# A change to a kernel

A Trainium2 kernel in raw Bass. Each change is traced through the code before it is run; then its result is given, and at the end why.

## The inputs

From the reference program:

~~~python
D_MODEL = 1024
BATCH = 1
SEQ = 128
DEPTH = 1
DEC_BATCH = 1
DEC_SEQ = 2048
PAST_LEN = 256
GRID_W = 64
CHUNK = 128
D_A = 1024
H_A = 4
DH_A = D_A // H_A
D_B = 1024
G_B = 4
DG_B = D_B // G_B
N_IF = 2 * 2 * H_A
N_IN = 5 * D_A + N_IF + 3 * D_B + 2 * D_MODEL
EPS = 1e-6
kernel_name = "hybrid_mlstm_gmlp_diffusion_step"
_drawn_inputs = setup_inputs
def setup_inputs(seed: int = 0) -> dict:
    key = jax.random.key(seed)
    ks = jax.random.split(key, 20)
    nrm = lambda k, shape, s: jax.random.normal(k, shape, jnp.float32) * s
    f_bias = jnp.linspace(3.0, 6.0, H_A, dtype=jnp.float32)
    b_if = jnp.stack([nrm(ks[9], (DEPTH, 2, H_A), 0.1),
                      f_bias + nrm(ks[10], (DEPTH, 2, H_A), 0.1)], axis=2)
    return {
        "x_prompt": nrm(ks[0], (BATCH, SEQ, D_MODEL), 1.0),
        "x_sample": nrm(ks[1], (DEC_BATCH, DEC_SEQ, D_MODEL), 1.0),
        "c": nrm(ks[2], (DEC_BATCH, D_MODEL), 1.0),
        "state_C": nrm(ks[3], (DEC_BATCH, DEPTH, 2, H_A, DH_A, DH_A), 0.5),
        "state_n": nrm(ks[4], (DEC_BATCH, DEPTH, 2, H_A, DH_A), 0.5),
        "state_m": nrm(ks[5], (DEC_BATCH, DEPTH, 2, H_A), 1.0),
        "c_ctx": nrm(ks[6], (D_MODEL,), 1.0),
        "norm_g": 1.0 + nrm(ks[7], (DEPTH, D_MODEL), 0.02),
        "w_ada": nrm(ks[8], (DEPTH, D_MODEL, 3 * D_MODEL), 0.5 * D_MODEL ** -0.5),
        "b_ada": nrm(ks[11], (DEPTH, 3 * D_MODEL), 0.02),
        "w_in": nrm(ks[12], (DEPTH, D_MODEL, N_IN), D_MODEL ** -0.5),
        "b_if": b_if,
        "g_sgu": 1.0 + nrm(ks[13], (DEPTH, D_B), 0.02),
        "w_s": nrm(ks[14], (DEPTH, G_B, CHUNK, CHUNK), CHUNK ** -0.5),
        "b_s": 1.0 + nrm(ks[15], (DEPTH, G_B, CHUNK), 0.1),
        "w_proj_a": nrm(ks[16], (DEPTH, D_A, D_MODEL), D_A ** -0.5),
        "w_proj_b": nrm(ks[17], (DEPTH, D_B, D_MODEL), D_B ** -0.5),
        "w_out": nrm(ks[18], (DEPTH, D_MODEL, D_MODEL), D_MODEL ** -0.5),
        "norm_f": 1.0 + nrm(ks[19], (D_MODEL,), 0.02),
    }
def setup_inputs(seed=0):
    import zlib
    import numpy as np
    out = dict(_drawn_inputs(seed))
    spreads = {}
    factors = {'state_C': 8.0,
     'state_n': 4.378,
     'state_m': 6.591,
     'g_sgu': 8.0,
     'b_s': 4.942,
     'norm_f': 2.84}
    for name, (base, spread) in spreads.items():
        noise = np.random.default_rng([zlib.crc32(name.encode()), seed]).standard_normal(out[name].shape)
        drawn = base * np.exp(spread * noise) if base else spread * noise
        out[name] = __import__('jax').numpy.asarray(drawn.astype(out[name].dtype))
    for name, factor in factors.items():
        out[name] = (out[name] * factor).astype(out[name].dtype)
    return out
~~~

## The kernel

This version passes the check below. Parts that the changes do not touch are left out, as marked.

~~~python
from contextlib import ExitStack
import concourse.bass as bass
from concourse import mybir
F32 = mybir.dt.float32
F32R = mybir.dt.float32r
ALU = mybir.AluOpType
ACT = mybir.ActivationFunctionType
P = 128
D = 1024
KT = D // P
H = 4
DH = D // H
HT = DH // P
N_IF = 2 * 2 * H
CTX = 1
LAT = 16
NC = CTX + LAT
# ... lines 18 to 22 left out
DE = DH + 1
# ... lines 24 to 26 left out
def wait(eng, sem, value):
    if not (isinstance(value, int) and value <= 0):
        eng.wait_ge(sem, value)
passed = []
def wait_alone(eng, sem, value):
    if not isinstance(value, int):
        eng.wait_ge(sem, value)
        eng.sem_inc(passed[-1], 1)
    elif value > 0:
        eng.wait_ge(sem, value)
def build(nc, x_prompt, x_sample, c, state_C, state_n, state_m, c_ctx, norm_g, w_ada, b_ada, w_in, b_if,
# ... lines 38 to 41 left out
    def sem(name, software_dma=False):
        if software_dma:
            return top.enter_context(nc.semaphore(name))
        made = nc.semaphore(name)
        held.append((made, made.__enter__()))
        return held[-1][1]
# ... lines 48 to 50 left out
            def _(pool):
                for _, s in held:
                    pool.sem_clear(s)
        while held:
            held.pop()[0].__exit__(None, None, None)
    def sb(stack, name, shape, dt=F32):
        return stack.enter_context(nc.sbuf_tensor(name, shape, dt))
    def ps(stack, name, shape):
        return stack.enter_context(nc.psum_tensor(name, shape, F32))
    def dram(name, shape):
        return nc.dram_tensor(name, shape, F32, kind="Internal").ap()
    w_in2 = w_in[0]
    qT_d, kT_d, gateA_d, u_d, sga_d, sgb_d, m_d = (
        dram(n, [KT, P, TOK]) for n in
        ("qT_d", "kT_d", "gateA_d", "u_d", "sga_d", "sgb_d", "m_d"))
    v_d = dram("v_d", [TOK, D])
# ... lines 67 to 69 left out
    r_d = dram("r_d", [2 * H, TOK])
    sp_d = dram("sp_d", [2 * H, NC])
    gate_d = dram("gate_d", [2, D])
    with top:
        passed.append(top.enter_context(nc.semaphore("passed")))
        ident = sb(top, "ident", [P, P])
        mask = sb(top, "mask", [P, 2, P])
        modT = sb(top, "modT", [P, 3 * KT, 2])
        modA = sb(top, "modA", [P, KT, 2])
        with ExitStack() as st:
# ... lines 80 to 95 left out
            GRP = 4
# ... lines 97 to 132 left out
                def _(act):
                    act.wait_ge(c_loaded, 64)
                    nc.scalar.activation(csig[:, :, :], cT[:, :, :], ACT.Sigmoid).then_inc(sig_done, 1)
# ... lines 136 to 172 left out
        cols = sb(top, "cols", [P, NC, 6 * H])
        spb = sb(top, "spb", [P, 2 * H, NC])
# ... lines 175 to 177 left out
            ysp = sb(st, "ysp", [P, 2, KT, TOK], F32R)
# ... lines 179 to 199 left out
    hi_done = [sem(f"n_hi_done{s}") for s in range(2)]
    lo_done = [sem(f"n_lo_done{s}") for s in range(2)]
    with ExitStack() as st:
        xt = sb(st, "n_xt", [P, 2, D])
# ... lines 204 to 214 left out
            def _(sp):
                def step(s, n, c, stream, t0):
                    wait_alone(sp, turned[s], n)
                    src = x_prompt[0] if c is None else x_sample[0][bass.ds(c * P, P), :]
                    sp.dma_start(xt[:, s, :], src).then_inc(x_loaded[s], 16)
                chunks(sp, step)
            @block.gpsimd
            def _(pool):
                def step(s, n, c, stream, t0):
                    pool.wait_ge(var_done[s], n + 1)
                    nc.gpsimd.tensor_tensor(ss[:, s, 2:3], ss[:, s, 1:2], ss[:, s, 3:4], ALU.pow).then_inc(rstd_done[s], 1)
                nc.gpsimd.memset(ss[:, :, 3:4], -0.5).then_inc(half_made, 1)
                pool.wait_ge(half_made, 1)
                chunks(pool, step)
            @block.scalar
            def _(act):
                def step(s, n, c, stream, t0):
                    act.wait_ge(x_loaded[s], (n + 1) * 16)
                    nc.scalar.activation(sq[:, :], xt[:, s, :], ACT.Square, accum_out=ss[:, s, 0:1]).then_inc(sq_done[s], 1)
                    act.wait_ge(mod_add[s], n + 1)
                    nc.scalar.activation(hsp[:, 0, :, bass.ds(t0, P)], hx[:, s, :, :], ACT.Copy).then_inc(hi_done[s], 1)
                chunks(act, step)
# ... lines 237 to 255 left out
            def _(pe):
                def step(s, n, c, stream, t0):
                    pe.wait_ge(scaled[s], n + 1)
                    wait(pe, mod_mul[s], n)
                    for k in range(KT):
                        last = nc.tensor.transpose(pt[s][:, k, :], xt[:, s, k * P:(k + 1) * P], ident[:, :])
                    last.then_inc(turned[s], 1)
                chunks(pe, step)
NP = 4
SETS = 2
class Phase:
    def __init__(self, kind, w, cols, outs, gain=None, add=False):
        self.kind, self.w, self.cols, self.outs, self.gain, self.add = kind, w, cols, outs, gain, add
        self.iters = {"if": 1, "nat": H, "mg": KT // (2 * SETS)}.get(kind, KT // SETS)
        blocks = (NC + 1) // 2 if kind == "nat" else NB
        self.last = blocks - 1
# ... lines 272 to 287 left out
    def __init__(self, base, per):
        self.base, self.per = base, per
    def at(self, i, more=0):
        return self.base + more + (self.per * i if self.per else 0)
class Step:
    def __init__(self, e, b, p, done, ready, sig, part, stored):
        self.e, self.b, self.p = e, b, p
        self.done, self.ready, self.sig, self.part, self.stored = done, ready, sig, part, stored
def plan(phases):
    names = ("done", "ready", "sig", "part", "stored")
    base = {n: [0] * NP for n in names}
# ... lines 299 to 304 left out
        per = {n: [sum(adds(n, b) for _, b in ph.steps if b % NP == p) for p in range(NP)] for n in names}
# ... lines 306 to 319 left out
def streamed_products(nc, sem, sb, ps, tag, res, phases):
    planned, stored_total = plan(phases)
    raw_loaded = sem(f"{tag}_raw_loaded")
# ... lines 323 to 328 left out
    part = [sem(f"{tag}_part{p}") for p in range(NP)]
    stored = [sem(f"{tag}_stored{p}", software_dma=True) for p in range(NP)]
    starts_with_if = phases[0].kind == "if"
    with ExitStack() as st:
        raw = sb(st, f"{tag}_raw", [P, KT, 2 * P])
# ... lines 334 to 336 left out
        def walk(eng, body):
            for ph, steps, used in planned:
                if ph.iters == 1:
                    for s in steps:
                        body(ph, s, 0, used)
                else:
                    with eng.Fori(0, ph.iters) as i:
                        for s in steps:
                            body(ph, s, i, used)
# ... lines 346 to 359 left out
        with nc.Block() as block:
            @block.sync
            def _(sp):
                def load(n, columns):
                    wait_alone(sp, w_all_lo, n)
                    for h, src in enumerate(columns):
                        sp.dma_start(raw[:, :, h * P:(h + 1) * P],
                                     src.rearrange("(k p) n -> p k n", p=P)).then_inc(raw_loaded, 16)
# ... lines 368 to 462 left out
            def _(pe):
                def body(ph, s, i, used):
# ... lines 465 to 468 left out
                    for h in range(1 if ph.kind == "if" else 2):
                        if ph.kind == "nat" and 2 * s.b + h >= NC:
                            continue
                        for k in range(KT):
                            for j, (wp, rp) in enumerate(((1, 0), (0, 1), (0, 0))):
# ... lines 474 to 478 left out
                                else:
                                    t0, width = BLOCKS[s.b]
                                    last = nc.tensor.matmul(bank[s.p][h][:, 0:width],
# ... lines 482 to 510 left out
def gate_phase(nc, sem, sb, ps, if_d, b_if, state_m, cols_d, r_d, sp_d, new_m, ident, cols, spb):
    loaded = sem("g_loaded")
# ... lines 513 to 515 left out
    back = sem("g_back")
# ... lines 517 to 519 left out
    with ExitStack() as st:
# ... lines 521 to 529 left out
        bias = sb(st, "g_bias", [H, 2, 2])
# ... lines 531 to 538 left out
        with nc.Block() as block:
            @block.gpsimd
            def _(pool):
                nc.gpsimd.memset(keep[:, :, :, :], 1.0).then_inc(const_rows, 1)
                pool.wait_ge(const_rows, 1)
                nc.gpsimd.memset(keep[:, 0, :, 0:1], 0.0).then_inc(const_rows, 1)
                nc.gpsimd.memset(keep[:, 1, :, P - 1:P], 0.0).then_inc(const_rows, 1)
# ... lines 546 to 569 left out
            def _(pe):
                pe.wait_ge(back, 32)
                for c in range(NC):
                    if c >= 2:
                        pe.wait_ge(taken, c - 1)
                    nc.tensor.transpose(pt[c % 2][:, :], rows[:, c * P:(c + 1) * P],
                                        ident[0:6 * H, 0:6 * H]).then_inc(turned, 1)
# ... lines 577 to 591 left out
            def _(dve):
                dve.wait_ge(const_rows, 3)
                for d in range(2):
# ... lines 595 to 599 left out
                    lat, ctx = slice(CTX * P, TOK), slice(0, CTX * P)
# ... lines 601 to 635 left out
def sgu_phase(nc, sem, sb, ps, vb_d, u_d, w_s, b_s, g_sgu, ident, ysp):
# ... lines 637 to 640 left out
    v_loaded, u_loaded, sq_done, var_done, rstd_done, v_scaled, mixed, mix_read, biased, gated, hi_done, lo_done = (
        two(n) for n in ("v_loaded", "u_loaded", "sq_done", "var_done", "rstd_done", "v_scaled", "mixed",
                         "mix_read", "biased", "gated", "hi_done", "lo_done"))
    with ExitStack() as st:
# ... lines 645 to 648 left out
        vt = sb(st, "s_vt", [P, 2, D])
# ... lines 650 to 652 left out
        yt = sb(st, "s_yt", [P, 2, KT, P])
# ... lines 654 to 660 left out
        with nc.Block() as block:
            @block.sync
            def _(sp):
# ... lines 664 to 668 left out
                def step(s, n, c):
# ... lines 670 to 672 left out
                    sp.dma_start(ut[:, s, :, :], u_d[:, :, bass.ds(c * P, P)].rearrange("k p t -> p k t")
# ... lines 674 to 676 left out
            def _(pool):
                def step(s, n, c):
                    wait_alone(pool, var_done[s], n + 1)
                    nc.gpsimd.tensor_tensor(ss[:, s, 2:3], ss[:, s, 1:2], ss[:, s, 3:4], ALU.pow).then_inc(rstd_done[s], 1)
                nc.gpsimd.memset(ss[:, :, 3:4], -0.5).then_inc(half_made, 1)
                pool.wait_ge(half_made, 1)
                chunks(pool, step)
            @block.scalar
            def _(act):
                def step(s, n, c):
                    act.wait_ge(v_loaded[s], 16 * n + 16)
                    nc.scalar.activation(sq[:, :], vt[:, s, :], ACT.Square, accum_out=ss[:, s, 0:1]).then_inc(sq_done[s], 1)
                    act.wait_ge(rstd_done[s], n + 1)
                    nc.scalar.activation(vt[:, s, :], vt[:, s, :], ACT.Copy, scale=ss[:, s, 2:3]).then_inc(v_scaled[s], 1)
                    act.wait_ge(gated[s], n + 1)
                    nc.scalar.activation(ysp[:, 0, :, bass.ds(c * P, P)], yt[:, s, :, :], ACT.Copy).then_inc(hi_done[s], 1)
                chunks(act, step)
            @block.tensor
            def _(pe):
                pe.wait_ge(const_loaded, 48)
                for g in range(H):
                    last = nc.tensor.transpose(pw[:, g, :], ws[:, g, :], ident[:, :])
                last.then_inc(w_turned, 1)
                pe.wait_ge(w_taken, 1)
                def step(s, n, c):
                    pe.wait_ge(v_scaled[s], n + 1)
                    wait(pe, mix_read[s], n)
                    for k in range(KT):
                        last = nc.tensor.matmul(pm[s][:, k, :], vt[:, s, k * P:(k + 1) * P], wsT[:, k // HT, :],
                                                start=True, stop=True)
                    last.then_inc(mixed[s], 1)
                chunks(pe, step)
            @block.vector
            def _(dve):
                dve.wait_ge(w_turned, 1)
                nc.vector.tensor_copy(wsT[:, :, :], pw[:, :, :]).then_inc(w_taken, 1)
                def step(s, n, c):
                    dve.wait_ge(sq_done[s], n + 1)
                    nc.vector.tensor_scalar(ss[:, s, 1:2], ss[:, s, 0:1], 1.0 / D, EPS, ALU.mult, ALU.add).then_inc(var_done[s], 1)
                    dve.wait_ge(mixed[s], n + 1)
                    wait(dve, lo_done[s], n)
                    for k in range(KT):
                        last = nc.vector.scalar_tensor_tensor(out=yt[:, s, k, :], in0=pm[s][:, k, :], scalar=gcol[:, k:k + 1],
                                                              in1=bsb[:, k // HT, :], op0=ALU.mult, op1=ALU.add)
                    last.then_inc(mix_read[s], 1)
                    dve.wait_ge(mix_read[s], n + 1)
                    dve.wait_ge(u_loaded[s], 16 * n + 16)
                    nc.vector.tensor_tensor(yt[:, s, :, :], yt[:, s, :, :], ut[:, s, :, :], ALU.mult).then_inc(gated[s], 1)
                    dve.wait_ge(hi_done[s], n + 1)
                    nc.vector.tensor_tensor(ysp[:, 1, :, bass.ds(c * P, P)], yt[:, s, :, :],
                                            ysp[:, 0, :, bass.ds(c * P, P)].bitcast(F32), ALU.subtract).then_inc(lo_done[s], 1)
                chunks(dve, step)
def mlstm_phase(nc, sem, sb, ps, qT_d, kT_d, v_d, gate_d, r_d, state_C, state_n, new_C, new_n,
                ident, mask, cols, spb, ysp):
# ... lines 731 to 749 stand in the diff
        kt = sb(st, "m_kt", [P, 2, SL, HT, P])
        vt = sb(st, "m_vt", [P, 2, SL, DE])
        rt = sb(st, "m_rt", [P, 2, SL, P])
        gt = sb(st, "m_gt", [P, 2, HT, P])
        pr = sb(st, "m_pr", [P, 2, P])
# ... lines 755 to 882 stand in the diff
                    elif w.ctx:
                        pe.wait_ge(ctx_c_taken, 2 * w.h + 1)
                    elif d == 0:
                        pe.wait_ge(ctx_c_taken, 2 * w.h + 2)
                        wait(pe, c_updated[1], w.l)
                    else:
                        pe.wait_ge(c_updated[0], w.l + 1)
                    for a in range(HT):
                        if w.ctx:
                            nc.tensor.matmul(pc[:, a, 0:DH], vt[:, d, s, a * P:(a + 1) * P], ke[:, d, :], start=True, stop=True)
                            last = nc.tensor.matmul(pc[:, a, DH:DE], ke[:, d, a * P:(a + 1) * P], vt[:, d, s, DH:DE],
                                                    start=True, stop=True)
                        else:
# ... lines 896 to 927 stand in the diff
                            wait(dve, ctx_stored, 64 * w.h)
                        else:
# ... lines 930 to 1025 stand in the diff
        return [sem(f"o_{name}{s}") for s in range(2)]
    half_made = sem("o_half_made")
    w_loaded, w_hi, w_lo, const_loaded = two("w_loaded"), sem("o_w_hi"), sem("o_w_lo"), sem("o_const")
    m_loaded, x_loaded, m_hi, m_lo, prod, gated, added, sq_done, var_done, rstd_done, out_done = (
        two(n) for n in ("m_loaded", "x_loaded", "m_hi", "m_lo", "prod", "gated", "added", "sq_done",
                         "var_done", "rstd_done", "out_done"))
    stored = [sem(f"o_stored{s}", software_dma=True) for s in range(2)]
    with ExitStack() as st:
        raw = sb(st, "o_raw", [P, 2, D])
        wsp = sb(st, "o_wsp", [P, 2, KT, D], F32R)
        mt = sb(st, "o_mt", [P, 2, KT, P])
        msp = sb(st, "o_msp", [P, 2, 2, KT, P], F32R)
        xt = sb(st, "o_xt", [P, 2, D])
        yt = sb(st, "o_yt", [P, 2, D])
        ot = sb(st, "o_ot", [P, 2, D])
        sq = sb(st, "o_sq", [P, D])
        ss = sb(st, "o_ss", [P, 2, 4])
        gb = sb(st, "o_gb", [P, 2, D])
        nf = sb(st, "o_nf", [P, D])
        pp = [ps(st, f"o_pp{s}", [P, 2, 512]) for s in range(2)]
        def chunks(eng, step):
            step(0, 0, 0, 0, None)
            with eng.Fori(0, LAT // 2) as i:
                step(1, i, 2 * i + 1, 1, 2 * i)
                step(0, i + 1, 2 * i + 2, 1, 2 * i + 1)
        with nc.Block() as block:
            @block.sync
            def _(sp):
                for k in range(KT):
                    if k >= 2:
                        sp.wait_ge(w_lo, k - 1)
                    sp.dma_start(raw[:, k % 2, :], w_out[k * P:(k + 1) * P, :]).then_inc(w_loaded[k % 2], 16)
                sp.dma_start(gb[:, :, :], gate_d.rearrange("(a j) n -> a j n", a=1).broadcast_to([P, 2, D])).then_inc(const_loaded, 16)
                sp.dma_start(nf[:, :], norm_f.rearrange("(a n) -> a n", a=1).broadcast_to([P, D])).then_inc(const_loaded, 16)
                def step(s, n, c, j, lat):
                    wait_alone(sp, m_lo[s], n)
                    sp.dma_start(mt[:, s, :, :], m_d[:, :, bass.ds(c * P, P)].rearrange("k p t -> p k t")).then_inc(m_loaded[s], 16)
                    wait_alone(sp, added[s], n)
                    sp.dma_start(xt[:, s, :], x_prompt[0] if lat is None else x_sample[0][bass.ds(lat * P, P), :]
# ... lines 1065 to 1067 left out
            def _(pool):
                def step(s, n, c, j, lat):
# ... lines 1070 to 1072 left out
                    pool.dma_start(y_prompt[0] if lat is None else y_sample[0][bass.ds(lat * P, P), :], ot[:, s, :]
# ... lines 1074 to 1077 left out
                pool.wait_ge(stored[0], 16 * (LAT // 2 + 1))
                pool.wait_ge(stored[1], 16 * (LAT // 2))
# ... lines 1080 to 1099 left out
            def _(pe):
                pe.wait_ge(w_lo, KT)
                def step(s, n, c, j, lat):
                    pe.wait_ge(m_lo[s], n + 1)
                    wait(pe, gated[s], n)
                    for half in range(2):
                        for k in range(KT):
                            for q, (mp, wp) in enumerate(((1, 0), (0, 1), (0, 0))):
                                last = nc.tensor.matmul(pp[s][:, half, :], msp[:, s, mp, k, :],
# ... lines 1109 to 1151 left out
def kernel(**inputs):
# ... lines 1153 to 1156 left out
    arrays, args = {}, []
    for name in _INS:
        a = _np.ascontiguousarray(inputs[name])
        arrays[f"in_{name}"] = a
        args.append(nc.dram_tensor(f"in_{name}", a.shape, mybir.dt.from_np(a.dtype), kind="ExternalInput").ap())
    for i, shape in enumerate(_OUTS):
        args.append(nc.dram_tensor(f"out_{i}", shape, F32, kind="ExternalOutput").ap())
# ... lines 1164 to 1166 left out
~~~

## The check

Each version is built for the chip and then run in the instruction-level simulator with its race detector on. The run must end, and the outputs must be finite and agree with the reference within bounds. A version can fail by a data race, a semaphore race, a deadlock, NaN or inf, wrong values, a read of memory that it has not written, or a refusal by the build. The simulator fills memory that was never written with NaN and refuses most reads of bytes that still belong to an earlier tile.

## Change 1, to the kernel above

~~~diff
--- before.py
+++ after.py
@@ -731,19 +731,17 @@
     def per(name, n=2):
         return [sem(f"m_{name}{d}") for d in range(n)]
     SL = 3
-    in_loaded = [[sem(f"m_in_loaded{d}{s}") for s in range(SL)] for d in range(2)]
-    g_loaded = per("g_loaded")
-    st_loaded, st_turned, st_taken = sem("m_st_loaded"), sem("m_st_turned"), sem("m_st_taken")
+    kr_loaded, q_loaded, v_loaded, c_done = ([[sem(f"m_{n}{d}{s}") for s in range(SL)] for d in range(2)]
+                                             for n in ("kr_loaded", "q_loaded", "v_loaded", "c_done"))
+    raw_loaded, n_loaded, st_turned, st_taken = per("raw_loaded"), sem("m_n_loaded"), sem("m_st_turned"), sem("m_st_taken")
     ones_made = sem("m_ones")
-    sk_done, s_read, arg_done, e_done, p_done, ke_done = (per(n) for n in (
-        "sk_done", "s_read", "arg_done", "e_done", "p_done", "ke_done"))
-    inter_done, inter_read, intra_done, x_done, den_done, rec_done = (per(n) for n in (
-        "inter_done", "inter_read", "intra_done", "x_done", "den_done", "rec_done"))
-    c_done = [[sem(f"m_c_done{d}{s}") for s in range(SL)] for d in range(2)]
-    neg_done, c_updated, h_done, hT_done, y_done, hi_done, lo_done = (per(n) for n in (
-        "neg_done", "c_updated", "h_done", "hT_done", "y_done", "hi_done", "lo_done"))
+    g_loaded = [sem(f"m_g_loaded{d}", software_dma=True) for d in range(2)]
+    (sk_done, masked, e_done, p_done, ke_done, inter_done, inter_read, intra_done, x_done, neg_done, den_done,
+     rec_done, c_updated, h_done, hi_done, lo_done) = (per(n) for n in (
+         "sk_done", "masked", "e_done", "p_done", "ke_done", "inter_done", "inter_read", "intra_done",
+         "x_done", "neg_done", "den_done", "rec_done", "c_updated", "h_done", "hi_done", "lo_done"))
+    hT_done, gated = sem("m_hT_done"), sem("m_gated")
     ctx_c_taken, ctx_stored = sem("m_ctx_c_taken"), sem("m_ctx_stored", software_dma=True)
-    STEPS = NC
     HALF = LAT // 2
     with ExitStack() as st:
         qt = sb(st, "m_qt", [P, 2, SL, HT, P])
@@ -755,128 +753,133 @@
         ke = sb(st, "m_ke", [P, 2, DH])
         it = sb(st, "m_it", [P, 2, DE])
         xt = sb(st, "m_xt", [P, 2, DE])
+        hs = sb(st, "m_hs", [P, 2, DH])
         dn = sb(st, "m_dn", [P, 2, 2])
-        yt = sb(st, "m_yt", [P, 2, HT, P])
         cc = sb(st, "m_cc", [P, HT, DE])
         hst = sb(st, "m_hst", [P, NC, DH])
         C = sb(st, "m_C", [P, 2 * H, HT, DE])
         psk = [ps(st, f"m_psk{d}", [P, 3, P]) for d in range(2)]
-        pin = [ps(st, f"m_pin{d}", [P, DE]) for d in range(2)]
         pnu = [ps(st, f"m_pnu{d}", [P, DE]) for d in range(2)]
+        pin = ps(st, "m_pin", [P, DE])
+        phT = ps(st, "m_phT", [P, 2, HT, P])
         pc = ps(st, "m_pc", [P, 2, 512])
         raw = hst[:, 0:2 * HT, :].rearrange("p (j a) k -> p j a k", a=HT)
-        if True:
-            with nc.Block() as block:
-                @block.sync
-                def _(sp):
-                    with nc.allow_non_contiguous_dma("normalisers"):
-                        for j in range(2 * H):
-                            d, h = j // H, j % H
-                            sp.dma_start(C[:, j, :, DH], state_n[0, 0, d, h].rearrange("(a p) -> p a", p=P)
-                                         ).then_inc(ones_made, 16)
-                    for j in range(2 * H):
-                        if j >= 2:
-                            sp.wait_ge(st_turned, j - 1)
-                        sp.dma_start(raw[:, j % 2, :, :], state_C[0, 0, j // H, j % H].rearrange("(a p) k -> p a k", p=P)
-                                     ).then_inc(in_loaded[0][j % 2], 16)
-                    sp.wait_ge(ones_made, 2 * H * 16)
-                @block.gpsimd
-                def _(pool):
-                    nc.gpsimd.memset(vt[:, :, :, DH:DE], 1.0).then_inc(st_loaded, 1)
-                    wait_alone(pool, st_loaded, 1)
-                @block.tensor
-                def _(pe):
-                    for j in range(2 * H):
-                        pe.wait_ge(in_loaded[0][j % 2], 16 * (j // 2 + 1))
-                        if j >= 2:
-                            pe.wait_ge(st_taken, j - 1)
-                        for a in range(HT):
-                            for b in range(HT):
-                                last = nc.tensor.transpose(pc[:, j % 2, b * DH + a * P:b * DH + (a + 1) * P],
-                                                           raw[:, j % 2, a, b * P:(b + 1) * P], ident[:, :])
-                        last.then_inc(st_turned, 1)
-                @block.vector
-                def _(dve):
-                    for j in range(2 * H):
-                        dve.wait_ge(st_turned, j + 1)
-                        nc.vector.tensor_copy(C[:, j, :, 0:DH], pc[:, j % 2, :].rearrange("p (b v) -> p b v", b=HT)
-                                              ).then_inc(st_taken, 1)
-        def head_walk(eng, ctx_step, lat_pair):
-            with eng.Fori(0, H) as h:
-                ctx_step(h)
-                for half in range(2):
-                    with eng.Fori(half * (HALF // 2), (half + 1) * (HALF // 2)) as i:
-                        lat_pair(h, i, half)
-        class Where:
-            def __init__(self, d, h, i, sub, half):
-                self.d, self.h = d, h
-                if sub is None:
-                    self.s, self.uses, self.n, self.l, self.c = 2, h, h * STEPS, h * LAT, 0
-                    self.f = h * (HALF + d)
-                    self.join, self.ctx = d == 1, True
-                else:
-                    self.s, self.uses = sub, h * HALF + i
-                    self.l = h * LAT + 2 * i + sub
-                    self.n = h * STEPS + 1 + 2 * i + sub
-                    self.c = CTX + 2 * i + sub if d == 0 else NC - 1 - 2 * i - sub
-                    self.join, self.ctx = half == 1, False
-                    self.f = h * (HALF + d) + d + (2 * i + sub - HALF if half else 0)
-        def walk(eng, stages):
-            def ctx_step(h):
-                for f in stages:
-                    for d in range(2):
-                        f(Where(d, h, 0, None, 0))
-            def lat_pair(h, i, half):
-                for sub in range(2):
-                    for f in stages:
-                        for d in range(2):
-                            f(Where(d, h, i, sub, half))
-            head_walk(eng, ctx_step, lat_pair)
         with nc.Block() as block:
             @block.sync
             def _(sp):
-                def load(w):
-                    d, s, c, h = w.d, w.s, w.c, w.h
-                    wait_alone(sp, c_done[d][s], w.uses)
-                    base = [(qt[:, d, s, :, :], qT_d[bass.ds(HT * h, HT), :, bass.ds(c * P, P)].rearrange("a p t -> p a t")),
-                            (kt[:, d, s, :, :], kT_d[bass.ds(HT * h, HT), :, bass.ds(c * P, P)].rearrange("a p t -> p a t")),
-                            (vt[:, d, s, 0:DH], v_d[bass.ds(c * P, P), bass.ds(h * DH, DH)]),
-                            (rt[:, d, s, :], r_d[bass.ds(H * d + h, 1), bass.ds(c * P, P)].broadcast_to([P, P]))]
-                    for dst, src in base:
-                        sp.dma_start(dst, src).then_inc(in_loaded[d][s], 16)
-                    if w.join:
-                        wait_alone(sp, y_done[d], w.f)
-                        sp.dma_start(gt[:, d, :, :], gate_d[bass.ds(HT * h, HT), :, bass.ds(c * P, P)].rearrange("a p t -> p a t")
-                                     ).then_inc(g_loaded[d], 16)
-                walk(sp, [load])
-            def loaded(eng, w):
-                base = 16 * H if w.d == 0 and not w.ctx else 0
-                eng.wait_ge(in_loaded[w.d][w.s], base + 64 * w.uses + 64)
+                with nc.allow_non_contiguous_dma("normalisers"):
+                    for j in range(2 * H):
+                        d, h = j // H, j % H
+                        sp.dma_start(C[:, j, :, DH], state_n[0, 0, d, h].rearrange("(a p) -> p a", p=P)
+                                     ).then_inc(n_loaded, 16)
+                for j in range(2 * H):
+                    if j >= 2:
+                        sp.wait_ge(st_turned, j - 1)
+                    sp.dma_start(raw[:, j % 2, :, :], state_C[0, 0, j // H, j % H].rearrange("(a p) k -> p a k", p=P)
+                                 ).then_inc(raw_loaded[j % 2], 16)
+                sp.wait_ge(n_loaded, 2 * H * 16)
+            @block.gpsimd
+            def _(pool):
+                nc.gpsimd.memset(vt[:, :, :, DH:DE], 1.0).then_inc(ones_made, 1)
+                pool.wait_ge(ones_made, 1)
             @block.tensor
             def _(pe):
-                def front(w):
-                    d, s = w.d, w.s
-                    loaded(pe, w)
+                for j in range(2 * H):
+                    pe.wait_ge(raw_loaded[j % 2], 16 * (j // 2 + 1))
+                    if j >= 2:
+                        pe.wait_ge(st_taken, j - 1)
+                    for a in range(HT):
+                        for b in range(HT):
+                            last = nc.tensor.transpose(pc[:, j % 2, b * DH + a * P:b * DH + (a + 1) * P],
+                                                       raw[:, j % 2, a, b * P:(b + 1) * P], ident[:, :])
+                    last.then_inc(st_turned, 1)
+            @block.vector
+            def _(dve):
+                for j in range(2 * H):
+                    dve.wait_ge(st_turned, j + 1)
+                    nc.vector.tensor_copy(C[:, j, :, 0:DH], pc[:, j % 2, :].rearrange("p (b v) -> p b v", b=HT)
+                                          ).then_inc(st_taken, 1)
+        class Step:
+            def __init__(self, h, j=None, slot=2, pair=0, join=False):
+                self.h, self.ctx, self.join, self.s = h, j is None, join, slot
+                if j is None:
+                    self.uses, self.n, self.l, self.c = h, h * (LAT + 1), h * LAT, (0, 0)
+                    self.f, self.t = (h * HALF, h * (HALF + 1)), h * (HALF + 1)
+                    self.finish = (1,)
+                else:
+                    self.uses, self.n, self.l = h * HALF + pair, h * (LAT + 1) + 1 + j, h * LAT + j
+                    self.c = (j + CTX, NC - 1 - j)
+                    self.f, self.t = (h * HALF + j - HALF, h * (HALF + 1) + 1 + j - HALF), h * (HALF + 1) + 1 + j - HALF
+                    self.finish = (0, 1) if join else ()
+        def latent(h, at, i=0):
+            return Step(h, 2 * i + at, at % 2, i + at // 2, at >= HALF)
+        def walk(eng, turn):
+            with eng.Fori(0, H) as h:
+                ctx = Step(h)
+                turn(None, ctx, None)
+                turn(ctx, latent(h, 0), None)
+                turn(latent(h, 0), latent(h, 1), ctx)
+                with eng.Fori(0, (HALF - 2) // 2) as i:
+                    for j in (1, 2):
+                        turn(latent(h, j, i), latent(h, j + 1, i), None)
+                turn(latent(h, HALF - 1), latent(h, HALF), None)
+                turn(latent(h, HALF), latent(h, HALF + 1), None)
+                with eng.Fori(0, (HALF - 2) // 2) as i:
+                    for j in (HALF + 1, HALF + 2):
+                        turn(latent(h, j, i), latent(h, j + 1, i), latent(h, j - 1, i))
+                turn(latent(h, LAT - 1), None, latent(h, LAT - 2))
+                turn(None, None, latent(h, LAT - 1))
+        def flat(x):
+            return x.rearrange("p a n -> p (a n)")
+        with nc.Block() as block:
+            @block.sync
+            def _(sp):
+                def turn(cur, w, prev):
+                    if w is None:
+                        return
+                    s, h = w.s, w.h
+                    for d in range(2):
+                        c = w.c[d]
+                        wait_alone(sp, c_done[d][s], w.uses)
+                        for dst, src in ((kt, kT_d), (qt, qT_d)):
+                            sp.dma_start(dst[:, d, s, :, :], src[bass.ds(HT * h, HT), :, bass.ds(c * P, P)]
+                                         .rearrange("a p t -> p a t")).then_inc((kr_loaded if dst is kt else q_loaded)[d][s], 16)
+                        sp.dma_start(rt[:, d, s, :], r_d[bass.ds(H * d + h, 1), bass.ds(c * P, P)].broadcast_to([P, P])
+                                     ).then_inc(kr_loaded[d][s], 16)
+                        sp.dma_start(vt[:, d, s, 0:DH], v_d[bass.ds(c * P, P), bass.ds(h * DH, DH)]
+                                     ).then_inc(v_loaded[d][s], 16)
+                walk(sp, turn)
+            def col(w, d, q):
+                return cols[:, bass.ds(w.c[d], 1), bass.ds((2 * q + d) * H + w.h, 1)].rearrange("p a b -> p (a b)")
+            def out_tile(w, d, part):
+                return ysp[:, part, bass.ds(HT * w.h, HT), bass.ds(w.c[d] * P, P)]
+            @block.tensor
+            def _(pe):
+                def scores(w, d):
+                    s = w.s
+                    pe.wait_ge(kr_loaded[d][s], 32 * w.uses + 32)
+                    pe.wait_ge(q_loaded[d][s], 16 * w.uses + 16)
                     wait(pe, ke_done[d], w.n)
                     for a in range(HT):
                         nc.tensor.matmul(psk[d][:, 0, :], kt[:, d, s, a, :], qt[:, d, s, a, :], start=(a == 0), stop=(a == HT - 1))
                     for a in range(HT):
                         last = nc.tensor.transpose(psk[d][:, 1 + a, :], kt[:, d, s, a, :], ident[:, :])
                     last.then_inc(sk_done[d], 1)
-                    if not w.ctx:
-                        wait(pe, c_updated[d], w.l)
-                        wait(pe, inter_read[d], w.l)
-                        for a in range(HT):
-                            last = nc.tensor.matmul(pin[d][:, :], qt[:, d, s, a, :],
-                                                    C[:, bass.ds(H * d + w.h, 1), a, :].rearrange("p a n -> p (a n)"),
-                                                    start=(a == 0), stop=(a == HT - 1))
-                        last.then_inc(inter_done[d], 1)
-                def middle(w):
-                    d, s = w.d, w.s
+                def from_state(w, d):
+                    wait(pe, c_updated[d], w.l)
+                    wait(pe, inter_read[1 - d], w.l + d)
+                    for a in range(HT):
+                        last = nc.tensor.matmul(pin[:, :], qt[:, d, w.s, a, :],
+                                                flat(C[:, bass.ds(H * d + w.h, 1), a, :]),
+                                                start=(a == 0), stop=(a == HT - 1))
+                    last.then_inc(inter_done[d], 1)
+                def within(w, d):
+                    pe.wait_ge(v_loaded[d][w.s], 16 * w.uses + 16)
                     pe.wait_ge(p_done[d], w.n + 1)
                     wait(pe, x_done[d], w.n)
-                    wait(pe, y_done[d], w.f)
-                    nc.tensor.matmul(pnu[d][:, :], pr[:, d, :], vt[:, d, s, :], start=True, stop=True).then_inc(intra_done[d], 1)
+                    nc.tensor.matmul(pnu[d][:, :], pr[:, d, :], vt[:, d, w.s, :], start=True, stop=True).then_inc(intra_done[d], 1)
+                def own_state(w, d):
+                    s = w.s
                     pe.wait_ge(ke_done[d], w.n + 1)
                     if w.ctx and d == 0:
                         wait(pe, c_updated[1], w.l)
@@ -896,32 +899,37 @@
                             last = nc.tensor.matmul(pc[:, a, 0:DE], ke[:, d, a * P:(a + 1) * P], vt[:, d, s, :],
                                                     start=True, stop=True)
                     last.then_inc(c_done[d][s], 1)
-                def back(w):
-                    d = w.d
-                    if w.join:
-                        pe.wait_ge(h_done[d], w.n + 1)
-                        for a in range(HT):
-                            last = nc.tensor.transpose(pnu[d][:, a * P:(a + 1) * P], xt[:, d, a * P:(a + 1) * P], ident[:, :])
-                        last.then_inc(hT_done[d], 1)
-                walk(pe, [front, middle, back])
-            def col(w, q):
-                return cols[:, bass.ds(w.c, 1), bass.ds((2 * q + w.d) * H + w.h, 1)].rearrange("p a b -> p (a b)")
+                def turn(cur, nxt, prev):
+                    for d in range(2):
+                        if cur and not cur.ctx:
+                            from_state(cur, d)
+                        if cur:
+                            within(cur, d)
+                    if cur:
+                        own_state(cur, 0)
+                    if prev and prev.finish:
+                        for d in prev.finish:
+                            pe.wait_ge(h_done[d], prev.n + 1)
+                        wait(pe, gated, prev.t)
+                        for d in prev.finish:
+                            for a in range(HT):
+                                last = nc.tensor.transpose(phT[:, d, a, :], hs[:, d, a * P:(a + 1) * P], ident[:, :])
+                        last.then_inc(hT_done, 1)
+                    if nxt:
+                        scores(nxt, 0)
+                    if cur:
+                        own_state(cur, 1)
+                    if nxt:
+                        scores(nxt, 1)
+                walk(pe, turn)
             @block.vector
             def _(dve):
-                def args(w):
-                    d, s = w.d, w.s
-                    loaded(dve, w)
-                    dve.sem_inc(passed[-1], 1)
-                    nc.vector.scalar_tensor_tensor(out=rt[:, d, s, :], in0=rt[:, d, s, :], scalar=col(w, 0), in1=mask[:, d, :],
-                                                   op0=ALU.add, op1=ALU.add).then_inc(arg_done[d], 1)
-                def probs(w):
-                    d = w.d
+                def probs(w, d):
                     dve.wait_ge(sk_done[d], w.n + 1)
                     dve.wait_ge(e_done[d], w.n + 1)
                     wait(dve, intra_done[d], w.n)
                     nc.vector.tensor_tensor(pr[:, d, :], psk[d][:, 0, :], rt[:, d, w.s, :], ALU.mult).then_inc(p_done[d], 1)
-                def update(w):
-                    d = w.d
+                def update(w, d):
                     dve.wait_ge(c_done[d][w.s], w.uses + 1)
                     if w.ctx:
                         if d == 0:
@@ -930,96 +938,124 @@
                             dve.wait_ge(ctx_stored, 64 * w.h + 32)
                         nc.vector.tensor_copy(cc[:, :, :], pc[:, :, 0:DE]).then_inc(ctx_c_taken, 1)
                     else:
-                        dve.wait_ge(inter_done[d], w.l + 1)
                         Cs = C[:, bass.ds(H * d + w.h, 1), :, :].rearrange("p a b n -> p (a b) n")
                         nc.vector.scalar_tensor_tensor(out=Cs, in0=Cs,
-                                                       scalar=spb[:, bass.ds(H * d + w.h, 1), bass.ds(w.c, 1)].rearrange("p a b -> p (a b)"),
+                                                       scalar=flat(spb[:, bass.ds(H * d + w.h, 1), bass.ds(w.c[d], 1)]),
                                                        in1=pc[:, :, 0:DE], op0=ALU.mult, op1=ALU.add).then_inc(c_updated[d], 1)
-                def num(w):
-                    d = w.d
+                def num(w, d):
                     dve.wait_ge(intra_done[d], w.n + 1)
                     if w.ctx:
                         nc.vector.tensor_copy(xt[:, d, :], pnu[d][:, :]).then_inc(x_done[d], 1)
                     else:
                         dve.wait_ge(inter_read[d], w.l + 1)
                         nc.vector.tensor_tensor(xt[:, d, :], pnu[d][:, :], it[:, d, :], ALU.add).then_inc(x_done[d], 1)
-                    dve.wait_ge(x_done[d], w.n + 1)
-                    nc.vector.scalar_tensor_tensor(out=dn[:, d, 1:2], in0=xt[:, d, DH:DE], scalar=-1.0, in1=col(w, 2),
-                                                   op0=ALU.mult, op1=ALU.max).then_inc(neg_done[d], 1)
-                    dve.wait_ge(neg_done[d], w.n + 1)
-                    nc.vector.tensor_tensor(dn[:, d, 0:1], dn[:, d, 1:2], xt[:, d, DH:DE], ALU.max).then_inc(den_done[d], 1)
-                    dve.wait_ge(den_done[d], w.n + 1)
-                    nc.vector.reciprocal(dn[:, d, 1:2], dn[:, d, 0:1]).then_inc(rec_done[d], 1)
-                def out(w):
-                    d = w.d
+                def den(w):
+                    for d in range(2):
+                        wait_alone(dve, x_done[d], w.n + 1)
+                        nc.vector.scalar_tensor_tensor(out=dn[:, d, 1:2], in0=xt[:, d, DH:DE], scalar=-1.0, in1=col(w, d, 2),
+                                                       op0=ALU.mult, op1=ALU.max).then_inc(neg_done[d], 1)
+                    for d in range(2):
+                        dve.wait_ge(neg_done[d], w.n + 1)
+                        nc.vector.tensor_tensor(dn[:, d, 0:1], dn[:, d, 1:2], xt[:, d, DH:DE], ALU.max).then_inc(den_done[d], 1)
+                    for d in range(2):
+                        dve.wait_ge(den_done[d], w.n + 1)
+                        nc.vector.reciprocal(dn[:, d, 1:2], dn[:, d, 0:1]).then_inc(rec_done[d], 1)
+                def out(w, d):
                     dve.wait_ge(rec_done[d], w.n + 1)
-                    mine = hst[:, bass.ds(w.c, 1), :].rearrange("p a n -> p (a n)")
-                    if w.join:
+                    mine = flat(hst[:, bass.ds(w.c[d], 1), :])
+                    if d in w.finish:
                         if w.ctx:
-                            dve.wait_ge(h_done[0], w.h * STEPS + 1)
+                            dve.wait_ge(h_done[0], w.n + 1)
                         else:
-                            dve.wait_ge(h_done[1 - d], w.h * STEPS + 1 + HALF)
-                        nc.vector.scalar_tensor_tensor(out=xt[:, d, 0:DH], in0=xt[:, d, 0:DH], scalar=dn[:, d, 1:2], in1=mine,
+                            dve.wait_ge(h_done[1 - d], w.h * (LAT + 1) + 1 + HALF)
+                        wait(dve, hT_done, w.t)
+                        nc.vector.scalar_tensor_tensor(out=hs[:, d, :], in0=xt[:, d, 0:DH], scalar=dn[:, d, 1:2], in1=mine,
                                                        op0=ALU.mult, op1=ALU.add).then_inc(h_done[d], 1)
                     else:
                         nc.vector.tensor_scalar(mine, xt[:, d, 0:DH], dn[:, d, 1:2], None, ALU.mult).then_inc(h_done[d], 1)
-                def gated(w):
-                    d = w.d
-                    if w.join:
-                        dve.wait_ge(hT_done[d], w.f + 1)
-                        dve.wait_ge(g_loaded[d], 16 * w.f + 16)
-                        wait(dve, lo_done[d], w.f)
-                        nc.vector.tensor_tensor(yt[:, d, :, :], pnu[d][:, 0:DH].rearrange("p (a t) -> p a t", a=HT),
-                                                gt[:, d, :, :], ALU.mult).then_inc(y_done[d], 1)
-                def low(w):
-                    d = w.d
-                    if w.join:
-                        dve.wait_ge(hi_done[d], w.f + 1)
-                        nc.vector.tensor_tensor(ysp[:, 1, bass.ds(HT * w.h, HT), bass.ds(w.c * P, P)], yt[:, d, :, :],
-                                                ysp[:, 0, bass.ds(HT * w.h, HT), bass.ds(w.c * P, P)].bitcast(F32),
-                                                ALU.subtract).then_inc(lo_done[d], 1)
-                walk(dve, [args, probs, update, num, out, gated, low])
+                def gate(w):
+                    dve.wait_ge(hT_done, w.t + 1)
+                    for d in w.finish:
+                        dve.wait_ge(g_loaded[d], 16 * w.f[d] + 16)
+                    ds = slice(w.finish[0], 2)
+                    nc.vector.tensor_tensor(gt[:, ds, :, :], phT[:, ds, :, :], gt[:, ds, :, :], ALU.mult).then_inc(gated, 1)
+                def turn(cur, nxt, prev):
+                    if cur:
+                        num(cur, 0)
+                        num(cur, 1)
+                        den(cur)
+                        update(cur, 0)
+                        out(cur, 0)
+                        out(cur, 1)
+                    if prev and prev.finish:
+                        gate(prev)
+                    if nxt:
+                        probs(nxt, 0)
+                    if cur:
+                        update(cur, 1)
+                    if nxt:
+                        probs(nxt, 1)
+                walk(dve, turn)
             @block.scalar
             def _(act):
-                def exps(w):
-                    d = w.d
-                    act.wait_ge(arg_done[d], w.n + 1)
-                    nc.scalar.activation(rt[:, d, w.s, :], rt[:, d, w.s, :], ACT.Exp).then_inc(e_done[d], 1)
-                def inter(w):
-                    d = w.d
-                    if not w.ctx:
-                        act.wait_ge(inter_done[d], w.l + 1)
-                        wait(act, x_done[d], w.n)
-                        nc.scalar.activation(it[:, d, :], pin[d][:, :], ACT.Copy, scale=col(w, 1)).then_inc(inter_read[d], 1)
-                def keys(w):
-                    d = w.d
+                def weights(w, d):
+                    act.wait_ge(masked[d], w.n + 1)
+                    nc.scalar.activation(rt[:, d, w.s, :], rt[:, d, w.s, :], ACT.Exp, bias=col(w, d, 0)).then_inc(e_done[d], 1)
+                def inter(w, d):
+                    act.wait_ge(inter_done[d], w.l + 1)
+                    wait(act, x_done[d], w.n)
+                    nc.scalar.activation(it[:, d, :], pin[:, :], ACT.Copy, scale=col(w, d, 1)).then_inc(inter_read[d], 1)
+                def keys(w, d):
                     act.wait_ge(p_done[d], w.n + 1)
-                    if w.ctx or w.s == 0:
-                        wait(act, c_done[d][1], w.h * HALF if w.ctx else w.uses)
-                        if not w.ctx:
-                            act.wait_ge(c_done[d][2], w.h + 1)
+                    if w.ctx:
+                        wait(act, c_done[d][1], w.h * HALF)
+                    elif w.s == 0:
+                        wait(act, c_done[d][1], w.uses)
+                        act.wait_ge(c_done[d][2], w.h + 1)
                     else:
                         act.wait_ge(c_done[d][0], w.uses + 1)
                     end = 0 if d else P - 1
                     nc.scalar.activation(ke[:, d, :], psk[d][:, 1:3, :].rearrange("p a t -> p (a t)"), ACT.Copy,
                                          scale=rt[:, d, w.s, end:end + 1]).then_inc(ke_done[d], 1)
-                def high(w):
-                    d = w.d
-                    if w.join:
-                        act.wait_ge(y_done[d], w.f + 1)
-                        nc.scalar.activation(ysp[:, 0, bass.ds(HT * w.h, HT), bass.ds(w.c * P, P)], yt[:, d, :, :],
-                                             ACT.Copy).then_inc(hi_done[d], 1)
-                walk(act, [exps, keys, inter, high])
+                def turn(cur, nxt, prev):
+                    if nxt:
+                        weights(nxt, 0)
+                        weights(nxt, 1)
+                    if cur and not cur.ctx:
+                        inter(cur, 0)
+                        inter(cur, 1)
+                    for d in prev.finish if prev else ():
+                        act.wait_ge(gated, prev.t + 1)
+                        nc.scalar.activation(out_tile(prev, d, 0), gt[:, d, :, :], ACT.Copy).then_inc(hi_done[d], 1)
+                    if nxt:
+                        keys(nxt, 0)
+                        keys(nxt, 1)
+                walk(act, turn)
             @block.gpsimd
             def _(pool):
-                with pool.Fori(0, H) as h:
-                    for d in range(2):
-                        wait_alone(pool, ctx_c_taken, 2 * h + d + 1)
-                        pool.dma_start(new_C[0, 0, d][bass.ds(h, 1)].rearrange("a (v p) k -> p (a v) k", p=P),
-                                       cc[:, :, 0:DH]).then_inc(ctx_stored, 16)
-                        with nc.allow_non_contiguous_dma("normalisers"):
-                            pool.dma_start(new_n[0, 0, d][bass.ds(h, 1)].rearrange("a (v p) -> p (a v)", p=P),
-                                           cc[:, :, DH]).then_inc(ctx_stored, 16)
+                def turn(cur, nxt, prev):
+                    if nxt:
+                        for d in range(2):
+                            wait_alone(pool, kr_loaded[d][nxt.s], 32 * nxt.uses + 32)
+                            nc.gpsimd.tensor_tensor(rt[:, d, nxt.s, :], rt[:, d, nxt.s, :], mask[:, d, :], ALU.add
+                                                    ).then_inc(masked[d], 1)
+                    if cur and cur.ctx:
+                        for d in range(2):
+                            wait_alone(pool, ctx_c_taken, 2 * cur.h + d + 1)
+                            pool.dma_start(new_C[0, 0, d][bass.ds(cur.h, 1)].rearrange("a (v p) k -> p (a v) k", p=P),
+                                           cc[:, :, 0:DH]).then_inc(ctx_stored, 16)
+                            with nc.allow_non_contiguous_dma("normalisers"):
+                                pool.dma_start(new_n[0, 0, d][bass.ds(cur.h, 1)].rearrange("a (v p) -> p (a v)", p=P),
+                                               cc[:, :, DH]).then_inc(ctx_stored, 16)
+                    for d in prev.finish if prev else ():
+                        wait_alone(pool, hi_done[d], prev.f[d] + 1)
+                        nc.gpsimd.tensor_tensor(out_tile(prev, d, 1), gt[:, d, :, :], out_tile(prev, d, 0).bitcast(F32),
+                                                ALU.subtract).then_inc(lo_done[d], 1)
+                    for d in cur.finish if cur else ():
+                        wait_alone(pool, lo_done[d], cur.f[d])
+                        pool.dma_start(gt[:, d, :, :], gate_d[bass.ds(HT * cur.h, HT), :, bass.ds(cur.c[d] * P, P)]
+                                       .rearrange("a p t -> p a t")).then_inc(g_loaded[d], 16)
+                walk(pool, turn)
                 pool.wait_ge(ctx_stored, 64 * H)
 def out_phase(nc, sem, sb, ps, m_d, w_out, gate_d, x_prompt, x_sample, norm_f, y_prompt, y_sample):
     def two(name):
~~~

### Trace

1. The diff, hunk by hunk.
 - Semaphores: `in_loaded` is split into `kr_loaded`, `q_loaded`, `v_loaded` [d][slot]. `masked`, `gated` and a single `hT_done` are new. `g_loaded` becomes a software-DMA semaphore.
 - Buffers: `m_yt` goes and `m_hs` [P,2,256] comes. `pin` becomes one tensor, and `phT` [P,2,2,128] is new.
 - State-load block: re-indented, with `raw_loaded`, `n_loaded` and `ones_made` renamed.
 - Walk: `Where`/`head_walk` become `Step`, `latent` and `turn(cur, nxt, prev)`, a software pipeline.
 - SP: no gate load any more.
 - PE: split into `scores`, `from_state`, `within`, `own_state`, plus transposes of `prev` into `phT`.
 - DVE: `args` and `low` go; `den` is interleaved over d; `gate` covers both directions.
 - ACT: the bias moves into Exp; the high part is read from `gt`.
 - Pool: mask add, low part, gate load, context stores.

2. Space. `m_yt` was 2·2·128·4 = 2048 bytes per partition; `m_hs` is 2·256·4 = 2048, so SBUF is unchanged. PSUM by banks: `psk` 2, `pnu` 2, `pin` 1, `phT` 2·2·128·4 = 2048 bytes = 1, `pc` 2, total 8. The old set was 2+2+2+2 = 8. It fits.

3. Does the walk visit each step once? HALF is 8.
 - Turns: (None,ctx), (ctx,0), (0,1,ctx).
 - First loop, 3 trips, cur = 1+2i and 2+2i: 1 to 6, nxt 2 to 7.
 - Then (7,8) and (8,9).
 - Second loop: cur 9 to 14, nxt 10 to 15, prev 8 to 13.
 - Then (15,None,14) and (None,None,15).
 Steps 0 to 15 and ctx each appear once as nxt and once as cur. The finishing ones (ctx, 8 to 15) appear once as prev. `pair = i + at // 2` equals j//2, because j = 2i+at. The counts are right.

4. Load counts. `kr_loaded` takes `kt` and `rt`, 32 per use, waited as `32 * w.uses + 32`. `q_loaded` and `v_loaded` take 16 each. Can a second load fill an earlier wait? A reload waits for `c_done[d][s] >= uses`. That increment follows PE's own waits on all three semaphores, and Pool's wait through `masked`, `e_done`, `p_done`, `ke_done`. No two generations are in flight together, so the DMA page's shared-semaphore hazard does not arise.

5. `rt` chain. Pool adds `mask` after `kr_loaded`; ACT waits `masked >= n+1` and computes exp(rt+mask+col); DVE waits `e_done`; `keys` reads the last or first column after `p_done`. The Trainium skill's ScalarE page gives func(scale·in+bias) with a [P,1] bias, the same sum in another order. Pool's operands are SBUF only. The values hold.

6. Single `pin`. d=0 waits `inter_read[1] >= l`, the previous latent's d=1 read. d=1 waits `inter_read[0] >= l+1`, this latent's d=0 read. At h=0, j=0: 0, then 1; at j=1: 1, then 2. Could this lock? ACT's `inter(cur, 0)` needs only `inter_done[0]` and old `x_done`, and earlier in its turn `weights(nxt)`, whose loads need prev's `c_done`. It closes.

7. DVE's `update` lost `dve.wait_ge(inter_done[d], w.l + 1)`. Is C overwritten under `from_state`? `num(cur, d)` earlier in the turn waits `inter_read[d] >= l+1`, which follows `inter_done`. Ordered.

8. `phT`, `hs` and `t`. Each head has 9 finishes: ctx t = 9h, step j t = 9h+1+j-8. For h=0: ctx 0, j=8 gives 1, j=15 gives 8; h=1 ctx gives 9. PE waits `gated >= prev.t` before overwriting `phT`. DVE waits `hT_done >= w.t` before overwriting `hs`, and `gate` waits `t+1`. PE and DVE therefore never share the `phT` bank at one time. PE waits `h_done[d] >= prev.n+1` for each finishing d, so `hs` is written first; ctx transposes only d=1 and `gate` reads only `slice(1, 2)`.

9. Cycle through `hT_done`? DVE `out(9)` waits for the transposes of 8. PE reaches them after `from_state(9)`, `within(9)` and `own_state(9, 0)`, whose `c_updated[1] >= l` came from DVE's preceding turn. The transposes' `gated` wait for 8 is t=1, the context gate, many turns earlier. No cycle. The interleave `probs(nxt,0)`, `update(cur,1)`, `probs(nxt,1)` matches PE's `scores(nxt,0)`, `own_state(cur,1)`, `scores(nxt,1)`. `keys(nxt,1)` needs `c_done[1]` of cur, issued by PE before `scores(nxt,1)`.

10. `pc`. `own_state(cur,1)` waits `c_updated[0] >= l+1` and the next d=0 waits `c_updated[1] >= l`. For ctx, d=1 waits `ctx_c_taken` 2h+1, and the first latent 2h+2. DVE's second context copy waits `ctx_stored >= 64h+32`; Pool issues those d=0 stores once `ctx_c_taken` is 2h+1, after the masks of latent 0, whose loads are independent of that copy. No lock.

11. `gt`. Pool loads cur's gate after `lo_done[d] >= cur.f[d]`. Counts: d=0 has 8 per head (j=8: f=8h), d=1 has 9 (ctx 9h, j=8: 9h+1). `lo` waits `hi_done`, which waits `gated`, so the old contents have been read by DVE, ACT and Pool before the DMA. `gate(cur)` falls in the next turn, after `g_loaded` 16f+16. Pool at j=9: masks 10, low part of 8 (needs `gate(8)` in this DVE turn), then loads gate 9. DVE's `gate(8)` needs the load issued one turn before. No cycle.

12. `hst` join. d=0 at j=8 reads chunk 9, written by d=1 at j'=7. The wait `17h+1+8` covers ctx and 0 to 7. j=15 reads chunk 16, written by j'=0. For ctx, `h_done[0] >= n+1`. Right.

13. `pnu` lost its `y_done` wait because transposes no longer land there; `x_done >= n` covers the one remaining reader. `ke` reuse: ctx waits `c_done[d][1] >= 8h`, slot 0 the slot-1 count or ctx, slot 1 `uses+1`. Right. `dn`: the second entry is rewritten by `reciprocal` only after `den_done`, and `out` waits `rec_done`.

14. New operand legality. Pool writes `ysp` as F32R with a subtract, inputs F32 in SBUF; DVE did the same operation before. The Trainium skill does not say that GpSimd cannot write this dtype, nor that it can, so a build refusal stays a small residual risk. `gate` has one PSUM input and one SBUF input, which VectorE may take. Non-finishing steps form f and t with `- HALF`, negative at h=0, but no wait uses them. Multiple waits before `out` and `gate` are each single-producer.

15. Weighing. Every reused buffer has a closing semaphore and every turn's waits point to earlier or independently reachable work. The riskiest new access is DVE's write to `hs` while PE transposes the previous step; `wait(dve, hT_done, w.t)` closes it. The residue is the F32R Pool output and unseen builder limits. The forecast is that the version passes.

Verdict before the run: it passes the check (chance of passing: 80 in 100).

### Result

The version passed the check.

## Why change 1 passed

A near version deadlocked:

~~~text
DeadlockException: Deadlock detected!
simulate(): machine quiescent with 14 timeline(s) still parked — deadlock:
  Core 0: PL waits for SP, SP waits for PL.
  The program has branches, so an instruction said to be still to come may never run.
  Core 0: PL is stuck at I-9735 (EventSemaphore, just before kernel.py:1043): m_kr_loaded00 (Sem218) is 160 and must be >= 192. SP I-7050 (DMACopy, kernel.py:844) adds 16 on each pass of its loop, and SP is stuck in that loop at I-7316; 7 more instructions would add to it.
[cut]
~~~

From that version to this one:

~~~diff
--- before.py
+++ after.py
@@ -736,7 +736,8 @@
     raw_loaded, n_loaded, st_turned, st_taken = per("raw_loaded"), sem("m_n_loaded"), sem("m_st_turned"), sem("m_st_taken")
     ones_made = sem("m_ones")
-    (g_loaded, sk_done, masked, e_done, p_done, ke_done, inter_done, inter_read, intra_done, x_done, neg_done, den_done,
+    g_loaded = [sem(f"m_g_loaded{d}", software_dma=True) for d in range(2)]
+    (sk_done, masked, e_done, p_done, ke_done, inter_done, inter_read, intra_done, x_done, neg_done, den_done,
      rec_done, c_updated, h_done, hi_done, lo_done) = (per(n) for n in (
-         "g_loaded", "sk_done", "masked", "e_done", "p_done", "ke_done", "inter_done", "inter_read", "intra_done",
+         "sk_done", "masked", "e_done", "p_done", "ke_done", "inter_done", "inter_read", "intra_done",
          "x_done", "neg_done", "den_done", "rec_done", "c_updated", "h_done", "hi_done", "lo_done"))
     hT_done, gated = sem("m_hT_done"), sem("m_gated")
@@ -848,8 +849,4 @@
                         sp.dma_start(vt[:, d, s, 0:DH], v_d[bass.ds(c * P, P), bass.ds(h * DH, DH)]
                                      ).then_inc(v_loaded[d][s], 16)
-                    for d in w.finish:
-                        wait_alone(sp, lo_done[d], w.f[d])
-                        sp.dma_start(gt[:, d, :, :], gate_d[bass.ds(HT * h, HT), :, bass.ds(w.c[d] * P, P)]
-                                     .rearrange("a p t -> p a t")).then_inc(g_loaded[d], 16)
                 walk(sp, turn)
             def col(w, d, q):
@@ -1055,4 +1052,8 @@
                         nc.gpsimd.tensor_tensor(out_tile(prev, d, 1), gt[:, d, :, :], out_tile(prev, d, 0).bitcast(F32),
                                                 ALU.subtract).then_inc(lo_done[d], 1)
+                    for d in cur.finish if cur else ():
+                        wait_alone(pool, lo_done[d], cur.f[d])
+                        pool.dma_start(gt[:, d, :, :], gate_d[bass.ds(HT * cur.h, HT), :, bass.ds(cur.c[d] * P, P)]
+                                       .rearrange("a p t -> p a t")).then_inc(g_loaded[d], 16)
                 walk(pool, turn)
                 pool.wait_ge(ctx_stored, 64 * H)
~~~

The easiest break was the gate load, because it waits for Pool's low part of the previous finishing step. The deciding rule comes from the code: SP and Pool each run their turns in order, so a load placed on SP must not wait for work that Pool does only after a later SP load.

In the near version SP's turn with `w` = step 9 loads its inputs and then meets `wait_alone(sp, lo_done[d], w.f[d])`, with `f` = 1 for d=0 at h=0. That count comes from the low part of step 8, which Pool makes in its turn with `cur` = 9 and `nxt` = 10. There Pool first waits `kr_loaded` for step 10, and SP would issue that load only after the gate wait.

The message fits exactly. `m_kr_loaded00` is slot 0, d=0; 192 = 32·5+32 is step 10, and 160 is the five loads of steps 0, 2, 4, 6 and 8. It says "PL waits for SP, SP waits for PL"; that SP's I-7316 is this `lo_done` wait is likely, since the message does not name it.

In the passing version Pool issues the load for `cur` after its own `lo_done` increment for `prev` in the same turn. SP then waits only for `c_done` inside its turns.

On a chip. No chip run of this version is shown, and a pass in the simulator leaves that open.

The trace in hindsight. The forecast was right. Step 11 decided it: it walks Pool's turn at j=9 as mask of 10, low part of 8, gate load of 9, and the gate load of step 8 is issued one turn before `gate(8)`. The counts of 8 and 9 finishes per head hold on recount.

Step 13 is loose: "slot 0 the slot-1 count or ctx". For slot 0 the code waits both `c_done[d][1]` at `w.uses` and `c_done[d][2]` at `w.h + 1`. 

Step 14 left open whether Pool may write the F32R part of `ysp`; the result settles this for the build and the simulator only. Step 15 called the `hs` write the riskiest access, whereas the near run broke at the gate load.

To carry over. When a software pipeline shifts work across turns, check each load that waits on another engine's result: if that engine reaches the result only after waiting for a later load on the same issuing queue, the two lock.
